# A change to a kernel

A Trainium2 kernel in raw Bass. Each change is traced through the code before it is run; then its result is given, and at the end why.

## The inputs

From the reference program:

~~~python
D_MODEL = 1024
BATCH = 1
SEQ = 256
DEPTH = 2
CHUNK = 64
GDN_HEADS = 8
GDN_DK = 128
GDN_DV = 128
GDN_CONV = 4
GDN_QK = GDN_HEADS * GDN_DK
GDN_V = GDN_HEADS * GDN_DV
GDN_IN = 2 * GDN_QK + 2 * GDN_V + 2 * GDN_HEADS
GDN_DT_MIN = 1e-3
GDN_DT_MAX = 1e-1
S5_GROUP = 16
S5_GROUPS = D_MODEL // S5_GROUP
S5_STATE = 64
S5_DT_MIN = 1e-3
S5_DT_MAX = 1e-1
D_FF = 11 * D_MODEL // 4
N_EXPERTS = 8
TOP_K = 2
D_FF_EXPERT = D_FF // 2
N_EVEN = (DEPTH + 1) // 2
N_ODD = DEPTH // 2
ALPHA = (2 * DEPTH) ** 0.25
BETA_INIT = (8 * DEPTH) ** -0.25
LN_EPS = 1e-5
NORM_EPS = 1e-6
DEPTH_2 = 1
MIX_WIDTH = D_MODEL
POOL_WIDTH = MIX_WIDTH // 2
POOL_WINDOWS = (2, 4, 8, 16)
N_POOL_GROUPS = len(POOL_WINDOWS)
POOL_GROUP = POOL_WIDTH // N_POOL_GROUPS
NA_WIDTH = MIX_WIDTH - POOL_WIDTH
NA_HEAD_DIM = 64
NA_HEADS = NA_WIDTH // NA_HEAD_DIM
GRID_W = 64
WIN_ROWS = 8
WIN_COLS = 16
COL_BLOCK = 16
COL_BAND = 2 * WIN_COLS
N_COL_BLOCKS = GRID_W // COL_BLOCK
D_FF_2 = 4 * D_MODEL
EPS = 1e-6
def setup_inputs(seed=0):
    out = dict(first_inputs(seed))
    for name, value in second_inputs(seed + 1).items():
        if name != "x":
            out[name + "_2"] = value
    return out
def setup_inputs(seed=0):
    import zlib
    import numpy as np
    out = dict(_drawn_inputs(seed))
    spreads = {}
    factors = {'gdn_norm_g': 8.0,
     's5_lam_re': 64.0,
     's5_lam_im': 21.404,
     's5_log_dt': 23.218,
     's5_b_re': 34.46,
     's5_b_im': 4.076,
     's5_c_re': 46.272,
     's5_c_im': 38.592,
     'moe_b_router': 8.0,
     'norm_mix_g_2': 4.599,
     'norm_mlp_g_2': 3.384,
     'final_g_2': 8.265}
    for name, (base, spread) in spreads.items():
        noise = np.random.default_rng([zlib.crc32(name.encode()), seed]).standard_normal(out[name].shape)
        drawn = base * np.exp(spread * noise) if base else spread * noise
        out[name] = jnp.asarray(drawn.astype(out[name].dtype))
    for name, factor in factors.items():
        out[name] = (out[name] * factor).astype(out[name].dtype)
    return out
~~~

## The kernel

This version passes the check below. Parts that the changes do not touch are left out, as marked.

~~~python
from contextlib import ExitStack
import numpy as np
import concourse.bass as bass
from concourse import mybir
P = 128
F32 = mybir.dt.float32
ALU = mybir.AluOpType
ACT = mybir.ActivationFunctionType
AX = mybir.AxisListType.X
SEQ, DM = 256, 1024
NT = SEQ // P
KT = DM // P
# ... lines 13 to 23 left out
S5_KERNEL_AT = (11, 14, 17, 20)
# ... lines 25 to 29 left out
GROUPS, STATE, GC = 64, 64, 16
PAIRS = GROUPS // 2
SUB = 8
NSUB = SEQ // SUB
PIECE = 8
NPIECE = PAIRS // PIECE
POOLS = (2, 4, 8, 16)
AH, AD = 8, 64
GRID, WCOL = 64, 16
# ... lines 39 to 42 left out
C_ID, C_TRI, C_LOW, C_ONE, C_REV, C_LV = 0, 1, 2, 3, 4, 5
LEVELS = 7
C_M0 = C_LV
C_EYE = C_LV + LEVELS
# ... lines 47 to 74 left out
def build(nc, A, out):
    with ExitStack() as ctx:
        def sb(name, shape):
            return ctx.enter_context(nc.sbuf_tensor(name, shape, F32))
        def sem(name):
            return ctx.enter_context(nc.semaphore(name))
        xres = sb("xres", [P, NT, DM])
        xT = sb("xT", [P, KT, SEQ])
# ... lines 83 to 85 left out
        arena = sb("arena", [P, 44288])
        banks = [ctx.enter_context(nc.psum_tensor(f"bank{i}", [P, 512], F32)) for i in range(8)]
        def region(off, *dims, parts=P):
            n = int(np.prod(dims))
            ap = arena[0:parts, off:off + n]
            if len(dims) == 1:
                return ap
            names = "abcde"[:len(dims)]
            return ap.rearrange(f"p ({' '.join(names)}) -> p {' '.join(names)}",
                                **{n: d for n, d in zip(names[1:], dims[1:])})
# ... lines 96 to 106 left out
        def mat(i):
            return const[:, i, :]
        def over(ap, n):
            return ap[:, None, :].broadcast_to((ap.shape[0], n, ap.shape[1]))
        def four(bank):
            return bank[:, :].rearrange("p (a b) -> p a b", a=4)
        ident = mat(C_ID)
# ... lines 114 to 122 left out
        a8 = vec(2, PAIRS)
        w_router = vec(KT, 8)
# ... lines 125 to 130 left out
        d_small = vec(PAIRS)
        vrows = xT[0:101, 0, 0:128]
# ... lines 133 to 148 left out
        f1 = [region(6144 * i, KT, FC * P) for i in range(FF_SETS)]
        f3 = [region(6144 * i + 2048, KT, FC * P) for i in range(FF_SETS)]
        f2 = [region(6144 * i + 4096, FC, DM) for i in range(FF_SETS)]
# ... lines 152 to 154 left out
        m1 = [region(early[2 * c], KT, EW1) for c in range(EC)]
        m3 = [region(early[2 * c + 1], KT, EW1) for c in range(EC)]
        m2 = [region(ESLAB * (2 + c), FE_T, EW2) for c in range(EC)]
        xg = region(33792, KT, P)
        msil = region(34816, 2, EW1)
        mh = region(35520, FE)
        macc = region(36928, NT, DM)
        mhT = region(38976, FE_T, P)
        ysb = region(40384, DM)
# ... lines 164 to 166 left out
        V = region(19968, 2, PAIRS, 9, GC)
        W1T = region(29184, 2, PAIRS, P)
        Wp = region(37376, 2, PIECE, SUB, GC)
        KD = region(39424, PIECE, P, parts=2 * GC)
        skip = region(40448, 4, GC, parts=2 * GC)
        Bb = region(40576, 2, PAIRS, GC)
        Ct = region(41600, 2, PAIRS, GC)
        pw = region(42624, 2, 9, PAIRS)
        pw_back = region(43200, 2, SUB, PAIRS)
        Bbd = region(43712, 2, PIECE, 2 * GC)
        B_raw = region(29184, 2, PAIRS, GC)
        C_raw = region(30208, 2, 8, STATE)
        lam_raw = region(31232, 2, STATE, parts=32)
        lam_raw2 = region(31360, 2, STATE, parts=32)
        lam = region(31488, 2, PAIRS)
        dts = region(31552, PAIRS)
        z = region(31584, 2, PAIRS)
        pw_mag = region(31648, 9, PAIRS)
        pw_ang = region(32192, 2, 9, PAIRS)
        pw_n = region(33280, 2, 9, PAIRS)
        sc = [region(34368 + 32 * i, PAIRS) for i in range(12)]
        sin_b = region(34752, PAIRS)
        tb = region(34784, PAIRS, GC)
        kzero = region(35296, 1024, parts=2 * GC)
# ... lines 191 to 203 stand in the diff
        ht = [region(35328 + 672 * i, 4, 2, PAIRS) for i in range(2)]
        hc = [region(35328 + 672 * i, 3, 7, PAIRS) for i in range(2)]
        p8 = region(43712, 2, 8, PAIRS)
        carry = region(18432, 4, 2, PAIRS)
        ebuf = region(18688, 4, 2, PAIRS)
        glu = [region(o_, KT, 512) for o_ in (4096, 39424, 8192, 12288)]
        gsig = region(33792, NT, DM)
# ... lines 211 to 218 left out
        in2 = [region(o_, KT, 512) for o_ in (20480, 24576, 28672, 16384)]
        out2 = [region(4096 * c, 4, DM) for c in range(2)]
        bias = region(8192, NT, AH, SEQ)
        poolw = region(12288, NT, 4, SEQ)
        wpool = region(14336, 4, P)
        amask = region(14848, GRID)
        mix_g = region(14848 + GRID, DM)
        up2 = [region(16384 + 4096 * c, KT, 512) for c in range(2)]
# ... lines 227 to 233 stand in the diff
        ba_w_loaded = sem("ba_w_loaded")
        ready = sem("consts_ready")
        vec_tr, vec_ok = sem("vec_transposed"), sem("vec_ok")
        slab = [sem(f"slab{i}_loaded") for i in range(9)]
# ... lines 238 to 252 left out
        y_done = sem("y_done")
        up_done, sil_done, h_done = sem("up_done"), sem("sil_done"), sem("h_done")
        down_done = sem("down_done")
        s5_loaded, s5_tr, s5_in, s5_read = sem("s5_loaded"), sem("s5_param_tr"), sem("s5_dt_ready"), sem("s5_param_read")
        s5_v, s5_a = sem("s5_by_vector"), sem("s5_by_scalar")
# ... lines 258 to 265 stand in the diff
        route_done, route_read, route_a = sem("route_done"), sem("route_read"), sem("route_a")
        chosen_ready, place_done, passes_ready = sem("chosen_ready"), sem("place_done"), sem("passes_ready")
        m_loaded = [sem(f"expert_slabs{i}_loaded") for i in range(2 * EC)]
        pick_ready, pickg_ready, gath_done, xg_ready = sem("pick_ready"), sem("pick_gate_ready"), sem("gather_done"), sem("xg_ready")
# ... lines 270 to 279 left out
        chain_v, chain_a, chain_p = sem("vector_chain"), sem("scalar_chain"), sem("pool_chain")
# ... lines 281 to 284 left out
        def load(eng, key, i, dst, src):
            sent[i] = sent.get(i, 0) + 16
            arrival[key] = (slab[i], sent[i])
            eng.dma_start(dst, src).then_inc(slab[i], 16)
        def arrived(eng, key):
            eng.wait_ge(*arrival[key])
        def after(eng, sem_, value):
            if not isinstance(value, int) or value > 0:
# ... lines 293 to 298 stand in the diff
            return eng_ns.tensor_tensor(dst, dst, t, ALU.subtract if sub else ALU.add)
        def s5_factors(pr, powers, n, tab):
            shape = (P, pr.stop - pr.start, n, GC)
            def power(c):
                return powers[:, c, :, pr].rearrange("p k a -> p a k")[:, :, :, None].broadcast_to(shape)
            def table(c):
                return tab[:, c, pr, None, :].broadcast_to(shape)
            return power, table
        def s5_v_table(eng_ns, link, pr, part, t):
            power, table = s5_factors(pr, pw, 9, Ct)
            n = pr.stop - pr.start
            dst = V[:, part, pr]
            tt = t[:, 0:n * 9 * GC].rearrange("p (a b c) -> p a b c", a=n, b=9)
            if part == 0:
                return table_product(eng_ns, link, dst, power(0), power(1), table(0), table(1), tt, True)
            link(table_product(eng_ns, link, dst, power(0), power(1), table(1), table(0), tt, False))
            return eng_ns.tensor_scalar(dst, dst, -1.0, None, ALU.mult)
        def s5_w_table(eng_ns, link, j, part, t):
            power, table = s5_factors(slice(PIECE * j, PIECE * (j + 1)), pw_back, SUB, Bb)
            tt = t[:, 0:PIECE * SUB * GC].rearrange("p (a b c) -> p a b c", a=PIECE, b=SUB)
# ... lines 319 to 321 left out
        def s5_pool(pool, link):
# ... lines 323 to 327 left out
            for gh in range(2):
                half = slice(64 * gh, 64 * gh + 64)
                pool.dma_start(dts[half], bass.AP(A["s5_log_dt"].tensor, 32 * gh, [[0, 64], [1, 32]])).then_inc(s5_loaded, 16)
                for i, name in enumerate(("s5_b_re", "s5_b_im")):
                    pool.dma_start(B_raw[half, i], A[name][0, 32 * gh:32 * gh + 32].rearrange("g p c -> p g c")).then_inc(s5_loaded, 16)
            with nc.allow_non_contiguous_dma("1024 values"):
                for gh in range(2):
                    pool.dma_start(d_col[GC * gh:GC * gh + GC], A["s5_d"][0, 512 * gh:512 * gh + 512].rearrange("(a c) -> c a", c=GC)).then_inc(s5_loaded, 16)
            link(nc.gpsimd.memset(kzero, 0.0))
            for q in range(4):
                pool.dma_start(k_dram[:, 8 * q:8 * q + 8, 0:P], kzero.rearrange("p (a b) -> p a b", a=8)).then_inc(kz_stored, 16)
            link(nc.gpsimd.memset(Bbd, 0.0))
            pool.wait_ge(bb_ready, 1)
            for j in range(NPIECE):
                pr = slice(PIECE * j, PIECE * (j + 1))
# ... lines 343 to 349 left out
                for gh in range(2):
                    half = slice(64 * gh, 64 * gh + 64)
                    link(nc.gpsimd.tensor_copy(Bbd[half, :, :, GC * gh:GC * gh + GC], Bb[half, :, pr]))
                s5_v_table(nc.gpsimd, link, pr, 1, t_p).then_inc(im_ready, 1)
                pool.wait_ge(im_ready, j + 1)
        def inverse_update(dve, V_, lv, j):
# ... lines 356 to 358 left out
            V_.tensor_tensor(DT[:, s], DT[:, s], four(banks[2 + j % 2]), ALU.subtract).then_inc(lv_pe, 1)
            if lv < LEVELS - 1:
                V_.tensor_tensor(D[:, s], D[:, s], four(banks[4 + j % 2]), ALU.subtract).then_inc(lv_pe, 1)
        @block.sync
        def _(sp):
# ... lines 364 to 368 left out
            for b in range(8):
                if b >= 4:
                    sp.wait_ge(in_tile, 4 * (b - 3))
                load(sp, ("gdn_in", b), b % 4, region(4096 * (b % 4), KT, 512), w_in[:, :, 512 * b:512 * b + 512])
# ... lines 373 to 383 left out
            for c in range(2):
                sp.wait_ge(in_tile, 4 * (c + 7))
                load(sp, ("gdn_out", c), 2 + c, region(4096 * (2 + c), 4, DM), rows(A["gdn_w_out"][0], 4 * c, 4))
            swiglu_loads(0)
            sp.wait_ge(y_done, 4)
# ... lines 389 to 392 left out
            for c in range(2):
                load(sp, ("s5_in", c), 7 + c, region(4096 * c, 4, DM), rows(A["s5_w_in"][0], 4 * c, 4))
            sp.wait_ge(kd_stored, 16 * NPIECE)
            sp.wait_ge(kz_stored, 64)
            sp.wait_ge(y_done, 8)
            for gh in range(2):
# ... lines 399 to 410 stand in the diff
                if i == 2:
                    sp.wait_ge(ys_done, NPIECE * 2)
                load(sp, ("glu", i), i, glu[i], w_glu[:, :, 512 * c:512 * c + 512])
            def expert_loads(e, k, first=False):
# ... lines 415 to 459 left out
        def _(pool):
            count = [0]
            def link(ins):
                count[0] += 1
                ins.then_inc(chain_p, 1)
                pool.wait_ge(chain_p, count[0])
# ... lines 466 to 468 left out
            pool.dma_start(region(38984, KT, 16), A["gdn_w_in"][0].rearrange("(k p) f -> p k f", p=P)[:, :, 4096:4112]).then_inc(ba_w_loaded, 16)
# ... lines 470 to 472 left out
            def norm_load(slot, name, off):
                pool.dma_start(norm_w[:, slot, :], every(A[name], DM, off)).then_inc(normw_loaded, 16)
# ... lines 475 to 477 left out
            for j in range(4):
                pool.wait_ge(dec_a, 2 * (j + 1))
                s = slice(4 * j, 4 * j + 4)
                nc.gpsimd.tensor_tensor(decL[:, s, :], decL[:, s, :], over(mat(C_LOW), 4), ALU.mult).then_inc(dec_ready, 1)
                nc.gpsimd.tensor_tensor(decT[:, s, :], decT[:, s, :], over(mat(C_TRI), 4), ALU.mult).then_inc(dec_ready, 1)
# ... lines 483 to 491 left out
            pool.wait_ge(v_ready, 2 * NPIECE)
            norm_load(0, "ln_g", DM)
            norm_load(1, "ln_b", DM)
# ... lines 495 to 502 left out
            pool.dma_start(mix_g, every(A["norm_mix_g_2"], DM)).then_inc(small_loaded, 16)
            for r in range(4):
                for i in range(4):
                    src = bass.AP(A["rpb_2"].tensor, (7 + i - r) * 31 - 48, [[1, GRID], [15 * 31, AH], [1, GRID]])
                    dst = bias[GRID * (r % 2):GRID * (r % 2) + GRID, r // 2, :, GRID * i:GRID * i + GRID]
                    pool.dma_start(dst, src).then_inc(b2_loaded, 16)
# ... lines 509 to 520 left out
        def _(dve):
            V_ = nc.vector
            count = [0]
            def link(ins):
                count[0] += 1
                ins.then_inc(chain_v, 1)
                dve.wait_ge(chain_v, count[0])
# ... lines 528 to 531 left out
            def take_xT():
                for j in (0, 2):
                    dve.wait_ge(xt_tr, 4 * seen_xt[0] + j + 1)
                    V_.tensor_copy(xT[:, 4 * (j % 2) + 0:4 * (j % 2) + 4, P * (j // 2):P * (j // 2) + P], four(banks[4 + j])).then_inc(xt_v, 1)
# ... lines 536 to 544 left out
            V_.tensor_tensor(tmp_a, ba[:, :, 8:16], over(dt_b, NT), ALU.add).then_inc(ba_v, 1)
# ... lines 546 to 598 left out
            for j in range(4):
# ... lines 600 to 608 left out
                V_.tensor_tensor(D[:, s], D[:, s], over(ident, 4), ALU.add).then_inc(kq_read, 1)
            for j in range(4):
                dve.wait_ge(d_tr, j + 1)
                V_.tensor_copy(DT[:, 4 * j:4 * j + 4], four(banks[4 + j])).then_inc(d_evac, 1)
            for lv in range(1, LEVELS):
                for j in range(4):
# ... lines 615 to 617 left out
                    V_.tensor_tensor(QT[:, s], four(banks[j % 2]), over(mat(C_LV + lv), 4), ALU.mult).then_inc(lv_qe, 1)
# ... lines 619 to 628 left out
            for h in range(8):
                dve.wait_ge(vk_tr, 5 + h // 4)
                V_.tensor_scalar(kd[:, h], four(banks[4 + h // 4])[:, h % 4], kdf[:, h:h + 1], None, ALU.mult).then_inc(vk_ready, 1)
            for j in range(2):
                dve.wait_ge(rec, j + 1)
                V_.tensor_copy(vn[:, 0, 4 * j:4 * j + 4], four(banks[6 + j])).then_inc(rec_ev, 1)
            for j in range(2):
                dve.wait_ge(rec, 3 + 2 * j)
                V_.tensor_copy(s1[:, 4 * j:4 * j + 4], four(banks[j])).then_inc(rec_ev, 1)
                dve.wait_ge(rec, 4 + 2 * j)
                V_.tensor_copy(o[:, 4 * j:4 * j + 4], four(banks[2 + j])).then_inc(rec_ev, 1)
# ... lines 640 to 648 left out
            for j in range(2):
                dve.wait_ge(rec, 9 + j)
                V_.tensor_copy(vn[:, 1, 4 * j:4 * j + 4], four(banks[6 + j])).then_inc(rec_ev, 1)
            def normalise(n):
# ... lines 653 to 655 left out
                V_.tensor_tensor(on, on, ss[:, :, None].broadcast_to((P, HEADS, P)), ALU.mult).then_inc(o_norm, 1)
            normalise(0)
            for j in range(2):
                dve.wait_ge(rec, 11 + j)
                V_.tensor_copy(o[:, 8 + 4 * j:12 + 4 * j], four(banks[j])).then_inc(rec_ev, 1)
            normalise(1)
            for j in range(4):
                dve.wait_ge(o_tr, j + 1)
                hs, ts = slice(4 * (j % 2), 4 * (j % 2) + 4), slice(P * (j // 2), P * (j // 2) + P)
                V_.scalar_tensor_tensor(oT[:, hs, ts], four(banks[4 + j]), vecT[:, 96:97], zT[:, hs, ts], ALU.mult, ALU.mult).then_inc(o_ready, 1)
# ... lines 666 to 669 left out
            def layer_norm(src, scale, signal):
# ... lines 671 to 679 left out
                def affine(n):
# ... lines 681 to 683 left out
                    V_.tensor_tensor(xres[:, n], xres[:, n], norm_w[:, 1], ALU.add).then_inc(norm_done, 1)
# ... lines 685 to 693 left out
            def from_banks(base):
                def src(n, hf):
                    dve.wait_ge(y_done, base + 2 * n + hf + 1)
# ... lines 697 to 707 left out
            def s5_angles():
# ... lines 709 to 712 left out
                dve.wait_ge(s5_in, 1)
                link(V_.tensor_tensor(z, lam, dts[:, None, :].broadcast_to((P, 2, PAIRS)), ALU.mult))
                for k in range(9):
                    V_.tensor_scalar(pw_mag[:, k], z[:, 0], float(k), None, ALU.mult)
                    V_.tensor_scalar(pw_ang[:, 1, k], z[:, 1], float(k), None, ALU.mult)
                    last = V_.tensor_scalar(pw_ang[:, 0, k], z[:, 1], float(k), float(np.pi / 2), ALU.mult, ALU.add)
# ... lines 719 to 723 left out
                link(V_.tensor_scalar(flat[1], flat[0], float(1 / (2 * np.pi)), ROUND, ALU.mult, ALU.add))
                link(V_.tensor_scalar(flat[1], flat[1], ROUND, None, ALU.subtract))
                link(V_.scalar_tensor_tensor(flat[0], flat[1], -C1, flat[0], ALU.mult, ALU.add))
                link(V_.scalar_tensor_tensor(flat[0], flat[1], -C2, flat[0], ALU.mult, ALU.add))
                link(V_.tensor_scalar(flat[0], flat[0], 3.1415925, -3.1415925, ALU.min, ALU.max))
                V_.tensor_scalar(sin_b, pw_ang[:, 1, 1], 0.5, None, ALU.mult).then_inc(s5_v, 1)
            def s5_powers():
# ... lines 731 to 734 left out
                for k in range(SUB):
                    V_.tensor_copy(pw_back[:, :, SUB - 1 - k, :], pw[:, :, k, :])
                link(V_.tensor_copy(a8, pw[:, :, 8, :]))
                th, ex1, s2, re, im, den, t1, t2 = sc[:8]
                link(V_.tensor_scalar(t1, th, -1.0, 1.0, ALU.mult, ALU.add))
# ... lines 740 to 743 left out
                link(V_.scalar_tensor_tensor(re, s2, -2.0, ex1, ALU.mult, ALU.add))
# ... lines 745 to 747 left out
                link(V_.tensor_tensor(den, t1, t2, ALU.add))
# ... lines 749 to 752 left out
                link(V_.tensor_tensor(t1, t1, t2, ALU.add))
# ... lines 754 to 758 left out
            def s5_input_table():
                fr, fi = sc[8:10]
                def wide(v):
                    return v[:, :, None].broadcast_to((P, PAIRS, GC))
# ... lines 763 to 779 stand in the diff
                if c >= 2:
                    dve.wait_ge(down_done, c - 1)
                V_.tensor_tensor(hT[:, c % 2, m % FC], hsil[:, m % 2], banks[4 + m % 2][:, SEQ:2 * SEQ], ALU.mult).then_inc(h_done, 1)
                if m == S5_FIRST:
# ... lines 784 to 790 left out
                for q in range(2):
                    if m - q in S5_TABLE_AT:
                        j = S5_TABLE_AT.index(m - q)
                        p0 = PIECE * j + 4 * q
# ... lines 795 to 801 stand in the diff
            for n in (1, 2, 4):
                by = slice(n - 1, n)
                re, im, t0, t1 = p8[:, 0, 0:n], p8[:, 1, 0:n], carry[:, 0:n, 0], ebuf[:, 0:n, 0]
                bre, bim = (p8[:, i, by].broadcast_to((P, n, PAIRS)) for i in range(2))
                link(V_.tensor_tensor(t0, im, bim, ALU.mult))
                link(V_.tensor_tensor(t1, re, bre, ALU.mult))
                link(V_.tensor_tensor(p8[:, 0, n:2 * n], t1, t0, ALU.subtract))
# ... lines 809 to 822 stand in the diff
                    src = banks[(2 * j + ri) % 4][:, :].rearrange("p (a b c) -> p a b c", a=8, b=2)
                    for gh in range(2):
                        half = slice(64 * gh, 64 * gh + 64)
                        last = V_.tensor_copy(E[half, ri, 8 * j:8 * j + 8], src[half, :, gh])
# ... lines 827 to 830 left out
            def advance(dst, h, power_re, power_im, e, t0, t1):
                V_.tensor_tensor(t0, h, power_re, ALU.mult)
                link(V_.tensor_tensor(t1, h, power_im, ALU.mult))
                link(V_.tensor_tensor(t0, t0, e, ALU.add))
                V_.tensor_tensor(dst[:, :, 0], t0[:, :, 0], t1[:, :, 1], ALU.subtract)
                link(V_.tensor_tensor(dst[:, :, 1], t0[:, :, 1], t1[:, :, 0], ALU.add))
            def power(i, n):
                return (p8[:, c, None, i:i + 1].broadcast_to((P, n, 2, PAIRS)) for c in range(2))
# ... lines 839 to 848 left out
            for ri in range(2):
                def pk(c):
                    return p8[:, c, None, 0:7].broadcast_to((P, 3, 7, PAIRS))
                def cb(c):
                    return carry[:, 1:4, c, None, :].broadcast_to((P, 3, 7, PAIRS))
                dst = Hb[:, 1:4, 1:8, ri]
                V_.tensor_tensor(hc[0], pk(0), cb(ri), ALU.mult)
                link(V_.tensor_tensor(hc[1], pk(1), cb(1 - ri), ALU.mult))
                link(V_.tensor_tensor(hc[0], hc[0], hc[1], ALU.subtract if ri == 0 else ALU.add))
                link(V_.tensor_tensor(dst, dst, hc[0], ALU.add))
            link(V_.tensor_copy(Hb[:, 1:4, 0], carry[:, 1:4]))
            dve.wait_ge(hbd_zero, 1)
            for ri in range(2):
                for gh in range(2):
                    half = slice(64 * gh, 64 * gh + 64)
                    V_.tensor_copy(Hbd[half, ri, :, gh], H[half, :, ri].rearrange("p n a -> p a n")).then_inc(h_bd, 1)
            for j in range(NPIECE):
                if j >= 2:
                    dve.wait_ge(yt_done, 2 * (j - 1))
                for i in range(2):
                    dve.wait_ge(ys_done, 2 * j + i + 1)
                    src = banks[i][0:64, :].rearrange("p (a s c) -> p s a c", a=4, s=SUB)
                    dst = y_sb[:, j % 2].rearrange("p s (a c) -> p s a c", c=GC)[:, :, 4 * i:4 * i + 4, :]
                    V_.tensor_copy(dst, src).then_inc(ys_read, 1)
# ... lines 873 to 882 left out
            for n in range(NT):
                dve.wait_ge(route_done, n + 1)
                link(V_.tensor_tensor(logits[:, n], banks[n][:, 0:8], router_b, ALU.add))
# ... lines 886 to 889 left out
            for n in range(NT):
                lg = logits[:, n]
                mine = lg[:, :, None].broadcast_to((P, 8, 8))
                other = lg[:, None, :].broadcast_to((P, 8, 8))
                ca, cb = (t.rearrange("p (a b) -> p a b", a=8) for t in (cmp_a, cmp_b))
                link(V_.tensor_tensor(ca, other, mine, ALU.is_equal))
                link(V_.tensor_tensor(ca, ca, mat(C_EYE)[:, 32:96].rearrange("p (a b) -> p a b", a=8), ALU.mult))
                link(V_.tensor_tensor(cb, other, mine, ALU.is_gt))
                link(V_.tensor_tensor(ca, ca, cb, ALU.add))
                link(V_.tensor_reduce(rank, ca, AX, ALU.add))
                link(V_.tensor_scalar(rank, rank, 2.0, None, ALU.is_lt))
                link(V_.tensor_scalar(etop[:, n, 1:2], etop[:, n, 1:2], 1.0, None, ALU.add))
# ... lines 902 to 926 left out
            def take_tokens(k):
                for i in range(2):
                    dve.wait_ge(gath_done, k * 2 + i + 1)
                    V_.tensor_copy(xg[:, 4 * i:4 * i + 4], four(banks[6 + i])).then_inc(xg_ready, 1)
# ... lines 931 to 936 left out
            with dve.Fori(0, n_pass * EXPERTS) as k:
# ... lines 938 to 948 left out
                for n in range(NT):
                    for hf in range(2):
                        dve.wait_ge(m_sc, k * 4 + 2 * n + hf + 1)
                        a = macc[:, n, 512 * hf:512 * hf + 512]
                        V_.tensor_tensor(a, banks[(2 if n == 0 else 6) + hf][:, :], a, ALU.add).then_inc(m_acc, 1)
# ... lines 954 to 956 left out
            def rms_norm(n, dst, weight, loaded, count):
# ... lines 958 to 960 left out
                V_.scalar_tensor_tensor(dst[:, n], xres[:, n], rstd[:, n:n + 1], weight, ALU.mult, ALU.mult).then_inc(norm_done, 1)
# ... lines 962 to 995 left out
            for i in range(8):
# ... lines 997 to 1002 left out
                V_.tensor_tensor(p, p, total[:, :, None].broadcast_to((P, 2, SEQ)), ALU.mult).then_inc(pn_ready, 1)
# ... lines 1004 to 1024 left out
        def _(act):
            A_ = nc.scalar.activation
            count = [0]
            def link(ins):
                count[0] += 1
                ins.then_inc(chain_a, 1)
                act.wait_ge(chain_a, count[0])
            seen_xt = [0]
            def take_xT():
                for j in (1, 3):
                    act.wait_ge(xt_tr, 4 * seen_xt[0] + j + 1)
                    nc.scalar.copy(xT[:, 4:8, P * (j // 2):P * (j // 2) + P], four(banks[4 + j])).then_inc(xt_a, 1)
# ... lines 1037 to 1056 left out
            for b in range(8):
                for m in range(4 * b, 4 * b + 4):
                    act.wait_ge(in_tile, m + 1)
                    if b < 6:
                        nc.scalar.copy(pre[:, m, CONV - 1:], banks[m % 3][:, 0:SEQ]).then_inc(pre_ready, 1)
# ... lines 1062 to 1087 left out
                vector_step()
                A_(rstd[:, n:n + 1], mv[:, n, 1:2], ACT.Sqrt, bias=eps_ln).then_inc(norm_a, 1)
                vector_step()
                A_(xres[:, n], xres[:, n], ACT.Identity, bias=shift[:, n:n + 1], scale=rstd[:, n:n + 1]).then_inc(norm_a, 1)
# ... lines 1092 to 1097 stand in the diff
                    act.wait_ge(bb_ready, 1)
                for h4 in range(2):
                    act.wait_ge(w_tr, 4 * j + 2 * ri + h4 + 1)
                    nc.scalar.copy(W1T[:, ri, PIECE * j + 4 * h4:PIECE * j + 4 * h4 + 4], four(banks[6 + h4])).then_inc(w_in, 1)
            for m in range(FC * FF_CHUNKS):
                if m in S5_TURN_AT:
                    take_w(S5_TURN_AT.index(m), 0)
# ... lines 1105 to 1108 left out
                if m == S5_FIRST - 1:
                    act.wait_ge(s5_loaded, 16 * 14)
                    A_(dts, dts, ACT.Exp, bias=zero_c).then_inc(s5_in, 1)
                if m == S5_FIRST + 1:
                    act.wait_ge(s5_v, 1)
                    A_(pw_mag, pw_mag, ACT.Exp, bias=zero_c)
                    A_(sc[0], z[:, 0], ACT.Tanh, bias=zero_c, scale=0.5)
                    A_(pw_ang, pw_ang, ACT.Sin, bias=zero_c)
# ... lines 1117 to 1129 stand in the diff
                    src = banks[4 + (2 * j + q) % 4][:, 0:256].rearrange("p (s g n) -> p g n s", s=4, g=2)
                    for gh in range(2):
                        dst = hidT[:, j + 4 * gh].rearrange("p (n s) -> p n s", s=SUB)[:, :, 4 * q:4 * q + 4]
                        A_(dst, src[:, gh], ACT.Gelu, bias=zero_c).then_inc(hid_ready, 1)
# ... lines 1134 to 1147 left out
            with act.Fori(0, n_pass * EXPERTS) as k:
# ... lines 1149 to 1155 left out
                def take_hT(t):
                    act.wait_ge(m_tr, k * 4 + t + 5)
                    if t == 0:
                        nc.scalar.copy(spread.rearrange("p a b -> p (a b)"), banks[4][:, 2 * P:4 * P])
                        nc.scalar.copy(mhT[:, 0:2].rearrange("p a b -> p (a b)"), banks[4][:, 0:2 * P]).then_inc(m_hT, 1)
                    else:
                        m = 3 * t - 1
                        nc.scalar.copy(mhT[:, m:m + 3].rearrange("p a b -> p (a b)"), banks[4 + t % 2][:, 0:3 * P]).then_inc(m_hT, 1)
# ... lines 1164 to 1171 left out
                for hf in range(2):
                    act.wait_ge(m_y, k * EC + EC + 2 * hf + 2)
                    nc.scalar.copy(ysb[:, 512 * hf:512 * hf + 512], banks[hf][:, :]).then_inc(m_yread, 1)
            layer_norm(0)
            layer_norm(1)
            def mean_square(n):
                link(A_(region(39936 + 1024 * n, 1024), xres[:, n], ACT.Square, bias=zero_c, accum_out=mv[:, n, 1:2]))
                A_(rstd[:, n:n + 1], mv[:, n, 1:2], ACT.Sqrt, bias=eps_rms, scale=1.0 / DM).then_inc(norm_a, 1)
# ... lines 1180 to 1208 left out
        def _(pe):
            mm = nc.tensor.matmul
            def transpose(dst, src):
                k = src.shape[0]
                if dst.shape[0] < P:
                    return mm(dst, src, const[0:k, C_ID, 0:k], start=True, stop=True)
                return nc.tensor.transpose(dst, src, const[0:k, C_ID, 0:k])
# ... lines 1216 to 1232 left out
            def token_major(bank, x, w, n, k0=0, total=KT):
                nk = w.shape[1]
                for k in range(nk):
                    last = mm(bank, x[:, k0 + k, P * n:P * n + P], w[:, k], start=(k0 + k == 0), stop=(k0 + k == total - 1))
                return last
# ... lines 1238 to 1248 left out
            def cumulated_g():
                pe.wait_ge(g_ready, 1)
                pe.wait_ge(vec_ok, 1)
                mm(banks[3][:, 0:16], mat(C_TRI), g.rearrange("p a b -> p (a b)"), start=True, stop=True).then_inc(grow_done, 1)
# ... lines 1253 to 1257 left out
            def square_sums(b):
# ... lines 1259 to 1261 left out
                for i in (2 * b, 2 * b + 1):
# ... lines 1263 to 1265 left out
                    mm(banks[4 + i % 4][:, :], mat(C_ONE), sq[:, i % 2, :], start=True, stop=True).then_inc(ss_ready, 1)
            for m in range(32):
# ... lines 1268 to 1276 left out
                t_form(banks[m % 3], region(4096 * (b % 4), KT, 512), m % 4).then_inc(in_tile, 1)
# ... lines 1278 to 1306 left out
            def level_p(lv, j):
# ... lines 1308 to 1312 left out
                for b in range(4 * j, 4 * j + 4):
                    last = mm(four(banks[2 + j % 2])[:, b % 4], D[:, b], QT[:, b], start=True, stop=True)
                    if lv < LEVELS - 1:
                        last = mm(four(banks[4 + j % 2])[:, b % 4], QT[:, b], D[:, b], start=True, stop=True)
# ... lines 1317 to 1324 left out
            for j in range(4):
                for b in range(4 * j, 4 * j + 4):
                    last = transpose(four(banks[j])[:, b % 4], qkvT[:, 16 + b % 8, P * (b // 8):P * (b // 8) + P])
                last.then_inc(vk_tr, 1)
            for j in range(2):
                for h in range(4 * j, 4 * j + 4):
                    last = transpose(four(banks[4 + j])[:, h % 4], qkvT[:, 8 + h, 0:P])
                last.then_inc(vk_tr, 1)
            def each(j, bank, pairs, sem_=rec):
                for h in range(4 * j, 4 * j + 4):
                    terms = pairs(h)
                    for t, (lhsT, rhs) in enumerate(terms):
                        last = mm(four(bank)[:, h % 4], lhsT, rhs, start=(t == 0), stop=(t == len(terms) - 1))
# ... lines 1338 to 1355 left out
            for j in range(4):
                pe.wait_ge(o_norm, j // 2 + 1)
                for i in range(4):
                    last = transpose(four(banks[4 + j])[:, i], o[:, 4 * j + i])
# ... lines 1360 to 1362 left out
            for n in range(NT):
                for hf in range(2):
                    for c in range(2):
                        arrived(pe, ("gdn_out", c))
                        last = token_major(banks[2 * n + hf][:, :], oT, region(4096 * (2 + c), 4, DM)[:, :, 512 * hf:512 * hf + 512], n, 4 * c)
                    last.then_inc(y_done, 1)
            make_xT(xres, 0)
            def s5_transposes(step):
                if step == 0:
                    pe.wait_ge(s5_loaded, 16 * 14)
                    for gh, raw in enumerate((lam_raw, lam_raw2)):
                        for i in range(2):
                            last = transpose(banks[6][64 * gh:64 * gh + 64, PAIRS * i:PAIRS * i + PAIRS], raw[:, i])
# ... lines 1376 to 1384 left out
            def s5_turn(j, ri):
                if ri == 0:
                    pe.wait_ge(w_ready, 2 * j + 2)
                    if j == 0:
                        pe.wait_ge(s5_read, 3)
                for h4 in range(2):
# ... lines 1391 to 1397 stand in the diff
            def s5_kernel(j, i):
                pe.wait_ge(v_ready, 2 * j + 2)
                pe.wait_ge(im_ready, j + 1)
                pe.wait_ge(w_in, 4 * j + 2 + i + 1)
                for a in range(4):
                    pr = 4 * i + a
                    for ri in range(2):
                        last = mm(four(banks[6 + i])[0:2 * GC, a], Bbd[:, ri, pr], V[:, ri, PIECE * j + pr, 0:SUB].rearrange("p k c -> p (k c)"),
                                  start=(ri == 0), stop=(ri == 1))
                last.then_inc(kd_done, 1)
            def s5_step(m, half):
# ... lines 1409 to 1412 left out
                if m in S5_TURN_AT:
                    s5_turn(S5_TURN_AT.index(m), half)
                if m in S5_KERNEL_AT:
                    s5_kernel(S5_KERNEL_AT.index(m), half)
            def swiglu_down(c):
                arrived(pe, ("ffn_w2", c))
                pe.wait_ge(h_done, FC * (c + 1))
                for n in range(NT):
                    for hf in range(2):
                        for k in range(FC):
                            last = mm(banks[2 * n + hf][:, :], hT[:, c % 2, k, P * n:P * n + P], f2[c % FF_SETS][:, k, 512 * hf:512 * hf + 512],
                                      start=(c == 0 and k == 0), stop=(c == FF_CHUNKS - 1 and k == FC - 1))
                        if c == FF_CHUNKS - 1:
                            last.then_inc(y_done, 1)
# ... lines 1427 to 1429 left out
            for c in range(FF_CHUNKS):
                arrived(pe, ("ffn_w3", c))
# ... lines 1432 to 1436 left out
                    t_form(banks[4 + m % 2], f3[c % FF_SETS], m % FC, at=SEQ).then_inc(up_done, 1)
                    s5_step(m, 1)
                if c:
                    swiglu_down(c - 1)
# ... lines 1441 to 1473 stand in the diff
                    if j >= 2:
                        pe.wait_ge(hid_ready, 4 * (j - 2) + 2 * q + 2)
                    for s in range(4):
                        last = transpose(banks[4 + (2 * j + q) % 4][:, 64 * s:64 * s + 64], y_sb[:, j % 2, 4 * q + s])
                    last.then_inc(yt_done, 1)
            for j in range(NPIECE):
                for i in range(2):
                    if j:
                        pe.wait_ge(ys_read, 2 * (j - 1) + i + 1)
                    for a in range(4):
                        pr = PIECE * j + 4 * i + a
                        dst = four(banks[i])
                        for ri in range(2):
# ... lines 1487 to 1493 stand in the diff
            y_transposes(NPIECE - 1)
            pe.wait_ge(hid_ready, 16)
            pe.wait_ge(ys_read, 8)
            for hf in range(2):
                for n in range(NT):
                    for c in range(2):
                        arrived(pe, ("glu", 2 * hf + c))
                        token_major(banks[4 * c + 2 * hf + n][:, :], hidT, glu[2 * hf + c], n).then_inc(glu_done, 1)
# ... lines 1502 to 1506 left out
            for n in range(NT):
                token_major(banks[n][:, 0:8], xT, w_router, n).then_inc(route_done, 1)
            pe.wait_ge(route_read, 2)
            pe.wait_ge(chosen_ready, 1)
            mm(banks[0][:, 0:EXPERTS], mat(C_TRI), chosen[:, 0], start=True, stop=True)
            mm(banks[1][:, 0:EXPERTS], mat(C_TRI), chosen[:, 1], start=True, stop=False)
            mm(banks[1][:, 0:EXPERTS], mat(C_ONE), chosen[:, 0], start=False, stop=True)
            mm(banks[2][:, 0:EXPERTS], mat(C_ONE), chosen[:, 0], start=True, stop=False)
            mm(banks[2][:, 0:EXPERTS], mat(C_ONE), chosen[:, 1], start=False, stop=True).then_inc(place_done, 1)
            pe.wait_ge(passes_ready, 1)
            def gather(k):
                pe.wait_ge(pick_ready, k + 1)
                for i in range(2):
                    for c in range(4):
                        for n in range(NT):
                            last = mm(four(banks[6 + i])[:, c], xres[:, n, P * (4 * i + c):P * (4 * i + c) + P], pick[:, n],
# ... lines 1523 to 1526 left out
            with pe.Fori(0, n_pass * EXPERTS) as k:
                def up(c):
# ... lines 1529 to 1531 left out
                    for kt in range(KT):
                        last = mm(banks[c % 2][:, 0:EW1], xg[:, kt], m1[c][:, kt], start=(kt == 0), stop=(kt == KT - 1))
# ... lines 1534 to 1536 left out
                    for kt in range(KT):
                        last = mm(banks[2 + c % 2][:, 0:EW1], xg[:, kt], m3[c][:, kt], start=(kt == 0), stop=(kt == KT - 1))
                    last.then_inc(m_up, 1)
                def hidden(t):
# ... lines 1541 to 1543 left out
                    bank = four(banks[4 + t % 2])
                    if t == 0:
                        pe.wait_ge(pickg_ready, k + 1)
                        for n in range(NT):
                            transpose(bank[:, 2 + n], pick_g[:, n])
# ... lines 1549 to 1551 left out
                    for i, m in enumerate(tiles):
                        last = transpose(bank[:, i], mh[:, P * m:P * m + P])
# ... lines 1554 to 1568 left out
                for c in range(EC):
                    pe.wait_ge(m_loaded[EC + c], (k + 1) * 16)
                    dst = banks[c // 2][:, EW2 * (c % 2):EW2 * (c % 2) + EW2]
                    for kt in range(FE_T):
                        last = mm(dst, mhT[:, kt], m2[c][:, kt], start=(kt == 0), stop=(kt == FE_T - 1))
# ... lines 1574 to 1583 left out
            for n in range(NT):
                token_major(banks[n][:, :], xT, in2[0], n).then_inc(p_done, 1)
# ... lines 1586 to 1594 left out
            for n in range(NT):
                pe.wait_ge(p_read_a, n + 1)
                token_major(banks[4 + n][:, :], xT, in2[3], n).then_inc(p_done, 1)
# ... lines 1598 to 1605 left out
            for gi in range(4):
# ... lines 1607 to 1609 left out
                mm(banks[6 + gi % 2][:, 0:SEQ], wpool[:, gi], poolT[:, gi], start=True, stop=True).then_inc(mix_done, 1)
# ... lines 1611 to 1697 left out
~~~

## The check

Each version is built for the chip and then run in the instruction-level simulator with its race detector on. The run must end, and the outputs must be finite and agree with the reference within bounds. A version can fail by a data race, a semaphore race, a deadlock, NaN or inf, wrong values, a read of memory that it has not written, or a refusal by the build. The simulator fills memory that was never written with NaN and refuses most reads of bytes that still belong to an earlier tile.

## Change 1, to the kernel above

~~~diff
--- before.py
+++ after.py
@@ -191,13 +191,11 @@
         flat_w = norm_w[:].rearrange("p a b -> p (a b)")
         t_p, t_v = flat_w[:, 0:PIECE * 9 * GC], flat_w[:, PIECE * 9 * GC:PIECE * 9 * GC * 3 // 2]
         d_col = d_small[0:2 * GC]
-        u_n = region(0, SUB, PAIRS * GC, parts=64)
-        u_r = region(4096, PAIRS, P, parts=64)
+        u_r = region(37376, PAIRS // 2, SUB, GC)
         y_sb = region(0, 2, SUB, P, parts=64)
         hidT = region(2048, KT, SEQ)
         T = region(8192, 2, PAIRS, P)
-        U = region(16384, PAIRS, 2, NSUB)
-        u_tok = region(16384, NT, DM)
+        U = region(16384, PAIRS // 2, 4, NSUB)
         E = region(37376, 2, PAIRS, NSUB)
         H = region(29184, NSUB, 2, PAIRS)
         Hbd = region(31232, 2, PAIRS, 2, NSUB)
@@ -227,7 +225,6 @@
         down2 = [region(24576 + 4096 * c, 4, DM) for c in range(2)]
         h2n = region(41984, NT, DM)
         mT = region(0, 2, 4, SEQ)
-        u_dram = nc.dram_tensor("u_scratch", (SEQ, DM), F32, kind="Internal").ap()
         k_dram = nc.dram_tensor("k_scratch", (2 * GC, PAIRS, 2 * P), F32, kind="Internal").ap()
         x_loaded, const_loaded, vecs_loaded = sem("x_loaded"), sem("const_loaded"), sem("vecs_loaded")
         normw_loaded, small_loaded = sem("normw_loaded"), sem("small_loaded")
@@ -258,8 +255,8 @@
         bb_ready, w_ready, w_tr, w_in, v_ready = sem("bb_ready"), sem("w_ready"), sem("w_tr"), sem("w1t_ready"), sem("v_ready")
         im_ready = sem("im_ready")
         kd_done, kd_ready, kd_stored, t_loaded = sem("kd_done"), sem("kd_ready"), sem("kd_stored"), sem("t_loaded")
-        kz_stored = sem("kz_stored")
-        u_sb, u_stored, un_loaded, ur_ready, u_tr, u_ready = sem("u_sb"), sem("u_stored"), sem("un_loaded"), sem("ur_ready"), sem("u_tr"), sem("u_ready")
+        kz_stored, kd_read = sem("kz_stored"), sem("kd_read")
+        u_done, ur_v, ur_a, u_tr, u_v, u_a = sem("u_done"), sem("ur_by_vector"), sem("ur_by_scalar"), sem("u_tr"), sem("u_by_vector"), sem("u_by_scalar")
         e_done, e_read, h_bd, hbd_zero = sem("e_done"), sem("e_read"), sem("h_bd"), sem("hbd_zero")
         ys_done, ys_read, yt_done, hid_ready = sem("ys_done"), sem("ys_read"), sem("yt_done"), sem("hid_ready")
         glu_done, sig_done, glu_read = sem("glu_done"), sem("sig_done"), sem("glu_read")
@@ -293,6 +290,10 @@
                 eng.wait_ge(sem_, value)
         def every(ap, n, off=0):
             return bass.AP(ap.tensor, ap.offset + off, [[0, P], [1, n]])
+        def by_group(bank):
+            return bank[:, :].rearrange("p (s a c) -> p a s c", s=2, c=GC)
+        def u_pair(pr):
+            return U[:, pr % 16, pr // 16::2]
         def table_product(eng_ns, link, dst, pa, pb, qa, qb, t, sub):
             link(eng_ns.tensor_tensor(dst, pa, qa, ALU.mult))
             link(eng_ns.tensor_tensor(t, pb, qb, ALU.mult))
@@ -399,12 +400,6 @@
                 for s in range(SUB):
                     sp.dma_start(T[GC * s:GC * (s + 1), gh],
                                  k_dram[GC * gh:GC * (gh + 1), :, (SUB - s) * GC:(SUB - s) * GC + P]).then_inc(t_loaded, 16)
-            sp.wait_ge(u_sb, 4)
-            sp.dma_start(u_dram.rearrange("(n p) d -> p n d", p=P), u_tok).then_inc(u_stored, 16)
-            sp.wait_ge(u_stored, 16)
-            for gh in range(2):
-                sp.dma_start(u_n[32 * gh:32 * gh + 32],
-                             u_dram[:, 512 * gh:512 * gh + 512].rearrange("(n s) d -> n s d", s=SUB)).then_inc(un_loaded, 16)
             w_glu = A["s5_w_glu"][0].rearrange("(k p) f -> p k f", p=P)
             sp.wait_ge(u_tr, 4)
             for i, c in enumerate((0, 2, 1, 3)):
@@ -763,17 +758,21 @@
                 link(table_product(V_, link, Bb[:, 0], wide(fr), wide(fi), B_raw[:, 0], B_raw[:, 1], tb, True))
                 table_product(V_, link, Bb[:, 1], wide(fr), wide(fi), B_raw[:, 1], B_raw[:, 0], tb, False).then_inc(bb_ready, 1)
                 dve.wait_ge(bb_ready, 1)
-            def s5_kernel_blocks(j):
+            def s5_take_kernel(j):
                 for i in range(2):
                     dve.wait_ge(kd_done, 2 * j + i + 1)
                     if i == 0 and j:
                         dve.wait_ge(kd_stored, 16 * j)
-                    kd_piece = KD[:, 4 * i:4 * i + 4]
-                    link(V_.tensor_copy(kd_piece, four(banks[6 + i])[0:2 * GC]))
-                    p0 = PIECE * j + 4 * i
-                    link(V_.tensor_tensor(skip, mat(C_EYE)[0:2 * GC, None, 0:GC].broadcast_to((2 * GC, 4, GC)),
-                                          d_col[:, p0:p0 + 4, None].broadcast_to((2 * GC, 4, GC)), ALU.mult))
-                    V_.tensor_tensor(kd_piece[:, :, 0:GC], kd_piece[:, :, 0:GC], skip, ALU.add).then_inc(kd_ready, 1)
+                    V_.tensor_copy(KD[:, 4 * i:4 * i + 4], four(banks[6 + i])[0:2 * GC]).then_inc(kd_read, 1)
+            def s5_skip_blocks(j, i):
+                kd_piece = KD[:, 4 * i:4 * i + 4]
+                p0 = PIECE * j + 4 * i
+                if j or i:
+                    dve.wait_ge(kd_ready, 2 * j + i)
+                link(V_.tensor_tensor(skip, mat(C_EYE)[0:2 * GC, None, 0:GC].broadcast_to((2 * GC, 4, GC)),
+                                      d_col[:, p0:p0 + 4, None].broadcast_to((2 * GC, 4, GC)), ALU.mult))
+                dve.wait_ge(kd_read, 2 * j + i + 1)
+                V_.tensor_tensor(kd_piece[:, :, 0:GC], kd_piece[:, :, 0:GC], skip, ALU.add).then_inc(kd_ready, 1)
             for m in range(FC * FF_CHUNKS):
                 c = m // FC
                 dve.wait_ge(sil_done, m + 1)
@@ -795,7 +794,10 @@
                         s5_v_table(V_, link, slice(p0, p0 + 4), 0, t_v).then_inc(v_ready, 1)
                         dve.wait_ge(v_ready, 2 * j + q + 1)
                 if m in S5_KERNEL_AT:
-                    s5_kernel_blocks(S5_KERNEL_AT.index(m))
+                    s5_take_kernel(S5_KERNEL_AT.index(m))
+                    s5_skip_blocks(S5_KERNEL_AT.index(m), 0)
+                if m - 1 in S5_KERNEL_AT:
+                    s5_skip_blocks(S5_KERNEL_AT.index(m - 1), 1)
             layer_norm(from_banks(4), ALPHA, 1)
             take_xT()
             link(V_.tensor_copy(p8[:, :, 0], a8))
@@ -809,14 +811,12 @@
                 link(V_.tensor_tensor(t0, im, bre, ALU.mult))
                 link(V_.tensor_tensor(t1, re, bim, ALU.mult))
                 link(V_.tensor_tensor(p8[:, 1, n:2 * n], t1, t0, ALU.add))
-            for i in range(4):
-                dve.wait_ge(y_done, 8 + i + 1)
-                V_.tensor_copy(u_tok[:, i // 2, 512 * (i % 2):512 * (i % 2) + 512], banks[i][:, :]).then_inc(u_sb, 1)
-            dve.wait_ge(un_loaded, 32)
-            V_.tensor_copy(u_r.rearrange("p a (s c) -> p a s c", c=GC), u_n.rearrange("p s (a c) -> p a s c", c=GC)).then_inc(ur_ready, 1)
-            for j in range(4):
+            for i in (0, 2):
+                dve.wait_ge(u_done, i + 1)
+                V_.tensor_copy(u_r[:, :, 2 * i:2 * i + 2], by_group(banks[i])).then_inc(ur_v, 1)
+            for j in (0, 2):
                 dve.wait_ge(u_tr, j + 1)
-                V_.tensor_copy(U[:, 8 * j:8 * j + 8].rearrange("p a b c -> p (a b c)"), banks[4 + j][:, :]).then_inc(u_ready, 1)
+                V_.tensor_copy(U[:, 4 * j:4 * j + 4].rearrange("p a b c -> p (a b c)"), banks[4 + j][:, :]).then_inc(u_v, 1)
             for j in range(NPIECE):
                 for ri in range(2):
                     dve.wait_ge(e_done, 2 * j + ri + 1)
@@ -1092,6 +1092,9 @@
             layer_norm(0)
             layer_norm(1)
             take_xT()
+            def store_kernel(j):
+                act.wait_ge(kd_ready, 2 * (j + 1))
+                act.dma_start(k_dram[:, PIECE * j:PIECE * (j + 1), P:2 * P], KD).then_inc(kd_stored, 16)
             def take_w(j, ri):
                 if j == 0:
                     act.wait_ge(kz_stored, 64)
@@ -1117,13 +1120,18 @@
                     A_(sin_b, sin_b, ACT.Sin, bias=zero_c).then_inc(s5_a, 1)
                 if m in S5_TURN_AT:
                     take_w(S5_TURN_AT.index(m), 1)
-                if m - 1 in S5_KERNEL_AT:
-                    j = S5_KERNEL_AT.index(m - 1)
-                    act.wait_ge(kd_ready, 2 * (j + 1))
-                    act.dma_start(k_dram[:, PIECE * j:PIECE * (j + 1), P:2 * P], KD).then_inc(kd_stored, 16)
+                if m - 2 in S5_KERNEL_AT:
+                    store_kernel(S5_KERNEL_AT.index(m - 2))
+            store_kernel(NPIECE - 1)
             layer_norm(0)
             layer_norm(1)
             take_xT()
+            for i in (1, 3):
+                act.wait_ge(u_done, i + 1)
+                nc.scalar.copy(u_r[:, :, 2 * i:2 * i + 2], by_group(banks[i])).then_inc(ur_a, 1)
+            for j in (1, 3):
+                act.wait_ge(u_tr, j + 1)
+                nc.scalar.copy(U[:, 4 * j:4 * j + 4].rearrange("p a b c -> p (a b c)"), banks[4 + j][:, :]).then_inc(u_a, 1)
             for j in range(NPIECE):
                 for q in range(2):
                     act.wait_ge(yt_done, 2 * j + q + 1)
@@ -1391,7 +1399,7 @@
                     if ri:
                         pe.wait_ge(w_in, 4 * j + h4 + 1)
                     elif j:
-                        pe.wait_ge(kd_ready, 2 * (j - 1) + h4 + 1)
+                        pe.wait_ge(kd_read, 2 * (j - 1) + h4 + 1)
                     for a in range(4):
                         last = transpose(four(banks[6 + h4])[:, a], Wp[:, ri, 4 * h4 + a].rearrange("p s c -> p (s c)"))
                     last.then_inc(w_tr, 1)
@@ -1441,33 +1449,39 @@
             swiglu_down(FF_CHUNKS - 1)
             make_xT(xres, 2)
             need_xT()
-            for n in range(NT):
-                for hf in range(2):
-                    for c in range(2):
-                        arrived(pe, ("s5_in", c))
-                        last = token_major(banks[2 * n + hf][:, :], xT, region(4096 * c, 4, DM)[:, :, 512 * hf:512 * hf + 512], n, 4 * c)
-                    last.then_inc(y_done, 1)
-            pe.wait_ge(ur_ready, 1)
+            x_sub = xT[:].rearrange("p k (n s) -> p k s n", s=SUB)
+            for s in range(SUB):
+                for k in range(KT):
+                    if s == 0:
+                        arrived(pe, ("s5_in", k // 4))
+                    w = region(4096 * (k // 4), 4, DM)[:, k % 4]
+                    for q in range(4):
+                        last = mm(banks[s // 2][32 * q:32 * q + 32, 256 * (s % 2):256 * (s % 2) + 256], x_sub[:, k, s], w[:, 256 * q:256 * q + 256],
+                                  start=(k == 0), stop=(k == KT - 1))
+                if s % 2:
+                    last.then_inc(u_done, 1)
+            pe.wait_ge(ur_v, 2)
+            pe.wait_ge(ur_a, 2)
             pe.wait_ge(w_in, 16)
             for j in range(4):
-                for a in range(8):
-                    last = transpose(banks[4 + j][:, 64 * a:64 * a + 64], u_r[:, 8 * j + a])
+                for a in range(4):
+                    last = transpose(four(banks[4 + j])[:, a], u_r[:, 4 * j + a].rearrange("p s c -> p (s c)"))
                 last.then_inc(u_tr, 1)
-            pe.wait_ge(u_sb, 4)
             for j in range(NPIECE):
-                pe.wait_ge(u_ready, j + 1)
+                if j < 2:
+                    pe.wait_ge(u_v, j + 1)
+                    pe.wait_ge(u_a, j + 1)
                 for ri in range(2):
                     i = 2 * j + ri
                     if i >= 4:
                         pe.wait_ge(e_read, i - 3)
                     for a in range(8):
                         pr = 8 * j + a
-                        last = mm(banks[i % 4][:, 64 * a:64 * a + 64], W1T[:, ri, pr], U[:, pr].rearrange("p a b -> p (a b)"), start=True, stop=True)
+                        last = mm(banks[i % 4][:, 64 * a:64 * a + 64], W1T[:, ri, pr], u_pair(pr), start=True, stop=True)
                     last.then_inc(e_done, 1)
             pe.wait_ge(e_read, 8)
             pe.wait_ge(h_bd, 4)
             pe.wait_ge(t_loaded, 16 * 16)
-            pe.wait_ge(u_ready, 4)
             def y_transposes(j):
                 for q in range(2):
                     pe.wait_ge(ys_read, 2 * j + 2)
@@ -1487,7 +1501,7 @@
                             mm(dst[0:64, a], Hbd[:, ri, pr].rearrange("p a b -> p (a b)"), V[:, ri, pr, 1:SUB + 1].rearrange("p k c -> p (k c)"),
                                start=(ri == 0), stop=False, skip_group_check=True)
                         for gh in range(2):
-                            last = mm(dst[32 * gh:32 * gh + 32, a], U[:, pr, gh], T[:, gh, pr], start=False, stop=(gh == 1), skip_group_check=True)
+                            last = mm(dst[32 * gh:32 * gh + 32, a], U[:, pr % 16, 2 * gh + pr // 16], T[:, gh, pr], start=False, stop=(gh == 1), skip_group_check=True)
                     last.then_inc(ys_done, 1)
                 if j:
                     y_transposes(j - 1)
~~~

### Trace

1. The diff, hunk by hunk:
   - Views: `u_n`, `u_tok` go. `u_r` moves to 37376 as [128,16,8,16]. `U` stays at 16384, reshaped to [16,4,32].
   - `u_dram` goes.
   - Semaphores: `kd_read` is added. `u_sb`..`u_ready` give way to `u_done, ur_v, ur_a, u_tr, u_v, u_a`.
   - Helpers `by_group` and `u_pair`.
   - SP: the trip of u through DRAM is removed.
   - Vector: `s5_kernel_blocks` is split into `s5_take_kernel` and `s5_skip_blocks`, the second half one m later.
   - Vector: copies of u from banks 0 and 2, and of U from banks 4 and 6.
   - Scalar: `store_kernel` at m-2 and once after the loop; copies from banks 1, 3, 5, 7.
   - PE: `s5_turn` waits on `kd_read`; the u matmuls write 32-partition tiles; 128-wide transposes; `u_pair` and the new `U` index in the y matmuls.

2. Bytes. `u_r` takes 16·8·16 = 2048 words, 37376..39424. That is exactly `Wp` (2·8·8·16 = 2048) and exactly `E`. `U` takes 16·4·32 = 2048 words, 16384..18432, ending where `carry` begins. No view grows past the arena.

3. Can `u_r` be written while `Wp` is still read? Outside the Pool instructions that build `Wp`, its readers are the PE transposes in `s5_turn`, all before the u matmuls on PE. The writers wait `u_done` >= i+1. The Trainium skill's TensorE page states that matmuls complete in program order, so `u_done` implies the turns are finished. Writes into `Wp` precede `w_ready`, on which the turns wait. Ordered.

4. Can `E` overwrite `u_r` early? Vector writes `E` after `e_done`; the E matmuls come after the transposes that read `u_r`, and after `pe.wait_ge(ur_a, 2)`. So both the reads by PE and Scalar's writes precede it.

5. Contents of the u matmuls. `x_sub[:, k, s]` is [128,32], tokens 8n+s. `w[:, 256*q:256*q+256]` is [128,256]. Output: `banks[s // 2]`, partitions 32q..32q+31, columns 256·(s%2). For s=0: bank 0, columns 0..255; s=1: bank 0, columns 256..511; s=7: bank 3, columns 256..511. All eight combinations of bank and half are written, at every quadrant.

6. Do the four interleaved groups destroy each other's written-bits? At k=0 each q issues `start`, clearing its bank × its own quadrant only: M=32 covers exactly one quadrant. The Trainium skill's PSUM page says groups in different quadrants of one bank are independent. For s=1 the k=0 start clears bits of s=0's columns, but that group has ended with k=7, and bits rather than data are cleared. The sums survive.

7. Is the output at partition 96 legal? The TensorE page lists tile positions 0/32/64/96, output start giving the column. K is 128 and both inputs start at partition 0. N=256 fp32 is half a bank. Legal by that rule.

8. Mapping. Partition 32q+n, column (s%2, a, c) holds token 8n+s, channel 256q+16a+c. `by_group` gives [128,16,2,16], matching `u_r[:, :, 2*i:2*i+2]`. The transpose of `u_r[:, 4*j+a]` is [128 (s c), 128 (q n)], placed in column block a of bank 4+j, then into `U[:, 4j+a]` as (q, n). Group is 16q+a.
   The old pair pr, half gh is group 32gh+pr, since channels split at 512·gh. So q = 2gh + pr//16, a = pr%16. `u_pair(0)` takes q = 0,2; `u_pair(17)` takes a=1, q = 1,3; `u_pair(31)` takes a=15, q = 1,3. The y matmul's `2 * gh + pr // 16` agrees. Rows (s c) agree with `T[GC*s:GC*(s+1), gh]`. Values match.

9. `u_pair` is [128,2,32] with step 64, feeding a 64-column output. Counts agree, 64 = 64; the moving operand is a regular pattern with partitions from dim 0. How the builder compares the ranks is not printed; nothing in the ISA shape is exceeded.

10. PSUM hand-over. Banks 0-3: the E matmuls rewrite them after `ur_v` >= 2 and `ur_a` >= 2, which are all four copies. This replaces the removed `u_sb` wait. Banks 4-7: before the transposes, `need_xT()` stands after `make_xT(xres, 2)`; its body is left out. Vector reads bank 0 while PE writes bank 1: different banks.

11. E waits. j=0 reads a 0..7: `U[0:4]` from Vector (u_v 1) and `U[4:8]` from Scalar (u_a 1). j=1 reads 8..15: u_v 2, u_a 2. j=2 and j=3 reuse a 0..15, already waited for. `y_transposes` reuses banks 4-7 after those same waits. The removed `u_ready, 4` leaves no hole.

12. SP removed waits. `u_tr` >= 4 remains before the glu loads. `glu[0]` overwrites s5_in's second slab, read before `u_tr`. `glu[1]` at 39424 covers `KD`; SP has already waited `kd_stored` 64. `y_sb` and `hidT` at 0..4096 are written only after `ys_done`, past the u matmuls.

13. Kernel blocks. m=11: take(0) copies both halves, `kd_read` 2; skip(0,0) waits `kd_read` 1, giving `kd_ready` 1. m=12: skip(0,1) waits `kd_ready` 1 before rewriting `skip`, then `kd_read` 2, giving 2. Scalar at m=13 waits `kd_ready` 2 and stores. m=14: take(1) waits `kd_stored` 16, already issued at m=13. No cycle: Vector's m=12 needs only `sil_done` 13, which precedes Scalar's store.

14. Last trip. `D_FF` = 2816 is 22 tiles, m = 0..21. skip(3,1) runs at m=21. Scalar's m-2=20 would need m=22, which never comes; the explicit `store_kernel(NPIECE - 1)` covers it. `kd_stored` reaches 64.
    Only one store is in flight at a time, because the next `kd_ready` follows a wait on the earlier store.

15. Is bank 6 rewritten before `KD` has taken it? Turn j waits `kd_read` 2(j-1)+h4+1, and that increment sits on the evacuating copy itself. For the last kernel, Vector's copies precede the `layer_norm` on which the xT transposes' data depend.

16. `y_done` used to reach 12 and now stops at 8. Printed absolute waits are 4 and 8, and `from_banks(4)` reaches 8. Later uses, if any, are in left-out lines.

17. Weighing: no fault was found. The riskiest new access is the interleaved accumulation into four quadrants of one bank, closed by `start=(k == 0)` on outputs that fill whole quadrants. The remaining doubt is builder acceptance of the [128,2,32] moving operand and of column position 96, together with unseen users of `y_done`. The forecast is a pass.

Verdict before the run: it passes the check (chance of passing: 80 in 100).

### Result

The version passed the check. It also gave the right result on a Trainium2 chip.

## Why change 1 passed

A near version failed with a data race:

~~~text
RaceCondition: Single-core race (core 0)
WRITE(arena) without proper synchronization with prior op READ(arena) which is DVE instruction #457, but this WRITE is only synchronized with DVE instructions through #456.
Prior Instruction I-1255 : DVE TensorTensor wait:S[kd_read]>=1 out=[dt.float32@arena_set+39424:[[44288, 32], [128, 4], [1, 16]]] in=[dt.float32@arena_set+39424:[[44288, 32], [128, 4], [1, 16]], dt.float32@arena_set+40448:[[44288, 32], [1, 64]]] op=AluOpType.add  update:S[kd_ready]++1
[cut]
~~~

From that version to this one:

~~~diff
--- before.py
+++ after.py
@@ -768,4 +768,6 @@
                 kd_piece = KD[:, 4 * i:4 * i + 4]
                 p0 = PIECE * j + 4 * i
+                if j or i:
+                    dve.wait_ge(kd_ready, 2 * j + i)
                 link(V_.tensor_tensor(skip, mat(C_EYE)[0:2 * GC, None, 0:GC].broadcast_to((2 * GC, 4, GC)),
                                       d_col[:, p0:p0 + 4, None].broadcast_to((2 * GC, 4, GC)), ALU.mult))
~~~

`skip` is one buffer used by every half block. In `s5_skip_blocks` the linked product writes it, then the closing add reads it and increments only `kd_ready`. The next call writes `skip` again on Vector.

The removed `s5_kernel_blocks` put `link(V_.tensor_copy(kd_piece, ...))` between that add and the next write, so its `chain_v` wait reached past the add. The split takes this copy away.

In its place stands `dve.wait_ge(kd_ready, 2 * j + i)`: call (0,1) waits 1, (1,0) waits 2, (3,1) waits 7. Each value is the count left by the previous call's add.

The near version lacks just these lines. Its message gives the prior read as I-1255, DVE #457, waiting `S[kd_read]>=1`, with inputs at 39424 (`KD`) and 40448 (`skip`): the add of call (0,0). The offending write is synchronised only through #456. The write is cut off; it is likely the product of call (0,1).

The rule comes from the message: the checker wants a write on Vector ordered after an earlier Vector instruction's read by a wait or an explicit drain, not by issue order. The Trainium skill's VectorE page says the DRAIN does not make a same-engine read-after-write safe; it measures no write-after-read, so harm from the near version on a chip is not run.

The trace in hindsight. The forecast was right. Step 13 decided it: "skip(0,1) waits `kd_ready` 1 before rewriting `skip`" is the ordering that the near version lacks. Step 17 instead named the interleaved quadrant sums as the riskiest access.

One clause of step 13 is too strong: Vector's m=12 does not need "only `sil_done` 13", because the printed `dve.wait_ge(down_done, c - 1)` under `if c >= 2:` applies there too. Its conclusion, no cycle, stands, since the run ended. Steps 10 and 16 rested on left-out lines: the body of `need_xT()` and later uses of `y_done`.

The build and the chip run settle the open doubts over the [128,2,32] moving operand and outputs starting at partition 96. The right result also supports the group mapping of step 8.

To carry over. When a block that reuses one scratch buffer is split or has a linked instruction moved out, check that the next write of the buffer still waits for its last read on the same engine.
